# A change to a kernel

A Trainium2 kernel in Tile for eight cores. Each change is traced through the code before it is run; then its result is given, and at the end why.

## The inputs

From the reference program:

~~~python
D_MODEL = 1024
BATCH = 1
SEQ = 2048
DEPTH = 2
N_META = 16
BLOCK = 128
META_PAD = BLOCK - N_META
HEAD_DIM = 64
ROPE_THETA = 10000.0
NORM_EPS = 1e-6
NEG_INF = -1e30
SWA_HEADS = D_MODEL // (2 * HEAD_DIM)
SWA_KV_HEADS = SWA_HEADS // 4
SWA_GROUP = SWA_HEADS // SWA_KV_HEADS
SWA_WINDOW = 128
SWA_WIDTH = SWA_HEADS * HEAD_DIM
SWA_KV_WIDTH = SWA_KV_HEADS * HEAD_DIM
CONV_CHANNELS = D_MODEL // 2
CONV_WIDTH = 31
CONV_LN_EPS = 1e-5
SB_HEADS = D_MODEL // HEAD_DIM
SB_WIDTH = SB_HEADS * HEAD_DIM
AB_SPLITS = (SWA_WIDTH, SWA_KV_WIDTH, SWA_KV_WIDTH, SWA_WIDTH, 2 * CONV_CHANNELS, CONV_CHANNELS)
AB_IN = sum(AB_SPLITS)
AB_MIX = SWA_WIDTH + CONV_CHANNELS
SB_SPLITS = (SB_WIDTH, SB_WIDTH, SB_WIDTH, SB_WIDTH)
SB_IN = sum(SB_SPLITS)
N_EVEN = (DEPTH + 1) // 2
N_ODD = DEPTH // 2
kernel_name = "hybrid_swa_conformer_stickbreaking_trunk"
_drawn_inputs = setup_float32
def setup_float32(seed: int = 0) -> dict:
    key = jax.random.key(0)
    ks = jax.random.split(key, 16)
    f32 = jnp.float32
    nrm = lambda k, s: jax.random.normal(k, s, dtype=f32)
    return {
        "x": nrm(ks[0], (BATCH, SEQ, D_MODEL)),
        "meta_tokens": nrm(ks[1], (N_META, D_MODEL)),
        "ab_pre_norm": 1.0 + 0.05 * nrm(ks[2], (N_EVEN, D_MODEL)),
        "ab_w_in": nrm(ks[3], (N_EVEN, D_MODEL, AB_IN)) * D_MODEL ** -0.5,
        "ab_sinks": nrm(ks[4], (N_EVEN, SWA_HEADS)),
        "ab_conv_w": nrm(ks[5], (N_EVEN, CONV_WIDTH, CONV_CHANNELS)) * CONV_WIDTH ** -0.5,
        "ab_conv_b": 0.02 * nrm(ks[6], (N_EVEN, CONV_CHANNELS)),
        "ab_conv_ln_g": 1.0 + 0.05 * nrm(ks[7], (N_EVEN, CONV_CHANNELS)),
        "ab_conv_ln_b": 0.02 * nrm(ks[8], (N_EVEN, CONV_CHANNELS)),
        "ab_w_pw2": nrm(ks[9], (N_EVEN, CONV_CHANNELS, CONV_CHANNELS)) * CONV_CHANNELS ** -0.5,
        "ab_w_out": nrm(ks[10], (N_EVEN, AB_MIX, D_MODEL)) * AB_MIX ** -0.5,
        "ab_post_norm": 1.0 + 0.05 * nrm(ks[11], (N_EVEN, D_MODEL)),
        "sb_pre_norm": 1.0 + 0.05 * nrm(ks[12], (N_ODD, D_MODEL)),
        "sb_w_in": nrm(ks[13], (N_ODD, D_MODEL, SB_IN)) * D_MODEL ** -0.5,
        "sb_w_out": nrm(ks[14], (N_ODD, SB_WIDTH, D_MODEL)) * SB_WIDTH ** -0.5,
        "sb_post_norm": 1.0 + 0.05 * nrm(ks[15], (N_ODD, D_MODEL)),
    }
def setup_float32(seed=0):
    import zlib
    import numpy as np
    out = dict(_drawn_inputs(seed))
    spreads = {}
    factors = {'ab_sinks': 8.0, 'ab_conv_ln_b': 3.337}
    for name, (base, spread) in spreads.items():
        noise = np.random.default_rng([zlib.crc32(name.encode()), seed]).standard_normal(out[name].shape)
        drawn = base * np.exp(spread * noise) if base else spread * noise
        out[name] = __import__('jax').numpy.asarray(drawn.astype(out[name].dtype))
    for name, factor in factors.items():
        out[name] = (out[name] * factor).astype(out[name].dtype)
    return out
def setup_inputs():
    return {k: jnp.asarray(v).astype(jnp.bfloat16) for k, v in setup_float32(0).items()}
~~~

## The kernel

This version passes the check below.

~~~python
import numpy as np
import ml_dtypes
import concourse.bass as bass
import concourse.tile as tile
from concourse import mybir
from concourse.kernels.custom_comms.mesh import tile_mesh_allgather_device
from concourse.libnrt import PhysicalAddress
from concourse.replica_groups import get_dma_mask_from_physical, logical_to_physical_core_id
F32 = mybir.dt.float32
BF = mybir.dt.bfloat16
I32 = mybir.dt.int32
ACT = mybir.ActivationFunctionType
ALU = mybir.AluOpType
AX = mybir.AxisListType
GROUPS = [list(range(8))]
NEG = -1e30
def input_shard_spec():
    return {}
def _consts():
    bf = ml_dtypes.bfloat16
    half = 32
    inv = 10000.0 ** (-np.arange(half, dtype=np.float64) / half)
    rope = np.zeros((8, 128, 2, 400), np.float32)
    for r in range(8):
        pos = np.concatenate([16 + 256 * r - 128 + np.arange(384), np.arange(16)]).astype(np.float64)
        ang = inv[:, None] * pos[None, :]
        rope[r, :, 0] = np.tile(np.cos(ang), (4, 1))
        rope[r, :, 1] = np.tile(np.sin(ang), (4, 1))
    rot = np.zeros((128, 128), np.float32)
    for h in range(2):
        for i in range(32):
            rot[64 * h + i, 64 * h + 32 + i] = -1.0
            rot[64 * h + 32 + i, 64 * h + i] = 1.0
    qi = np.arange(128)[:, None]
    kj = np.arange(128)[None, :]
    m0 = np.zeros((8, 128, 2, 272), np.float32)
    m0[:, :, :, 16:144] = np.where(kj > qi, 0.0, NEG)[None, :, None]
    m0[:, :, :, 144:272] = np.where(kj <= qi, 0.0, NEG)[None, :, None]
    m0[0, :, 0, 16:144] = NEG
    mm = np.where(np.arange(16)[None, :] <= np.arange(16)[:, None], 0.0, NEG).astype(np.float32)
    pad = np.zeros((8, 128, 256), np.float32)
    for row in (0, 64):
        pad[0, row, 0:112] = -60000.0
        pad[0, row, 128:240] = -60000.0
    flag = np.zeros((8, 128, 2), np.float32)
    flag[1:, :, 0] = 1.0
    flag[0, :, 1] = 1.0
    cmask = np.zeros((128, 32), np.float32)
    cmask[np.arange(128), np.arange(128) % 32] = 0.5
    packa = np.zeros((128, 304), np.float32)
    packa[:, 0:128] = np.eye(128)
    packa[:, 128:256] = rot.T
    packa[:, 256:288] = cmask
    packa[0:16, 288:304] = mm
    packb = np.concatenate([rope.reshape(8, 128, 800), m0.reshape(8, 128, 544), flag, pad[:, :, 0:128]], axis=2)
    return dict(packa=packa.astype(bf), packb=packb.astype(bf))
def _peer(arm, rank):
    phys = logical_to_physical_core_id(arm.logical - arm.logical % 8 + rank)
    return PhysicalAddress.from_phys(phys), get_dma_mask_from_physical(arm.pa.phys, phys)
def _engines_from(arm, rank):
    phys = logical_to_physical_core_id(arm.logical - arm.logical % 8 + rank)
    return bin(get_dma_mask_from_physical(phys, arm.pa.phys)).count("1")
def kernel(tc, ins, outs):
    nc = tc.nc
    out = outs[0]
    C = _consts()
    cd = {k: nc.inline_tensor(v, name="k_" + k) for k, v in C.items()}
    pid = nc.partition_id()
    x = ins["x"]
    POOL, SP = mybir.EngineType.Pool, mybir.EngineType.SP
    gath_in = nc.dram_tensor("gath_in", [128, 2176], BF)
    gath = nc.dram_tensor("gath", [8, 128, 2176], BF)
    cwdram = nc.dram_tensor("cwdram", [4, 8, 512], BF)
    ubd = [nc.dram_tensor("ubd%d" % j, [256, 336], BF) for j in range(2)]
    og1 = nc.dram_tensor("og1", [8, 128, 1024], BF)
    import contextlib
    with contextlib.ExitStack() as st:
        cpool = st.enter_context(tc.sbuf_pool(name="const", bufs=1))
        keep = st.enter_context(tc.sbuf_pool(name="keep", bufs=1))
        psA = st.enter_context(tc.psum_pool(name="psA", bufs=2))
        psB = st.enter_context(tc.psum_pool(name="psB", bufs=1))
        psT = st.enter_context(tc.psum_pool(name="psT", bufs=1))
        xin = keep.tile([128, 3, 1024], BF, name="xin")
        xm = keep.tile([16, 1024], BF, name="xm")
        hstart = (pid * 256 + 1920) % 2048
        nc.sync.dma_start(out=xin[:, 1, :], in_=x[0, bass.ds(pid * 256, 128), :])
        nc.sync.dma_start(out=xin[:, 2, :], in_=x[0, bass.ds(pid * 256 + 128, 128), :])
        nc.sync.dma_start(out=xin[:, 0, :], in_=x[0, bass.ds(hstart, 128), :])
        packa = cpool.tile([128, 304], BF, name="packa")
        nc.scalar.dma_start(out=packa[:], in_=cd["packa"][:, :])
        ident, rotT, cmask, mm = packa[:, 0:128], packa[:, 128:256], packa[:, 256:288], packa[0:16, 288:304]
        vecs = cpool.tile([28, 128], BF, name="vecs")
        vl = [("ab_pre_norm", 8), ("ab_conv_b", 4), ("ab_conv_ln_g", 4), ("ab_conv_ln_b", 4), ("sb_pre_norm", 8)]
        vo = [0, 8, 12, 16, 20]
        nc.scalar.dma_start(out=vecs[0:8, :], in_=ins["ab_pre_norm"][0, :].rearrange("(c p) -> c p", p=128))
        nc.scalar.dma_start(out=xm[:], in_=ins["meta_tokens"][:, :])
        sink = cpool.tile([128, 8], BF, name="sink")
        nc.scalar.dma_start(out=sink[:], in_=ins["ab_sinks"][0, :].partition_broadcast(128))
        w_in_d = ins["ab_w_in"][0].rearrange("(c p) n -> p c n", p=128)
        l0 = contextlib.ExitStack()
        w0 = l0.enter_context(tc.sbuf_pool(name="w0", bufs=1))
        lw = contextlib.ExitStack()
        win = lw.enter_context(tc.sbuf_pool(name="win", bufs=1, side="right"))
        wq = win.tile([128, 8, 768], BF, name="wq")
        wglu = win.tile([128, 8, 1024], BF, name="wglu")
        wga = win.tile([128, 8, 512], BF, name="wga")
        wgb = win.tile([128, 8, 512], BF, name="wgb")
        packb = cpool.tile([128, 1474], BF, name="packb")
        nc.sync.dma_start(out=packb[:], in_=cd["packb"][bass.ds(pid, 1)].rearrange("o p a -> (o p) a"))
        rope = packb[:, 0:800].rearrange("p (a t) -> p a t", a=2)
        m0 = packb[:, 800:1344].rearrange("p (a t) -> p a t", a=2)
        pad = packb[:, 1346:1474]
        nc.sync.dma_start(out=wq[:], in_=w_in_d[:, :, 0:768])
        nc.sync.dma_start(out=wglu[:], in_=w_in_d[:, :, 1280:2304])
        cwr = cpool.tile([128, 4, 32], BF, name="cwr")
        nc.sync.dma_start(out=wga[:], in_=w_in_d[:, :, 768:1280])
        nc.sync.dma_start(out=wgb[:], in_=w_in_d[:, :, 2304:2816])
        wpw = w0.tile([128, 4, 512], BF, name="wpw")
        wo0 = w0.tile([128, 8, 1024], BF, name="wo0")
        gpost = cpool.tile([128, 2, 1024], BF, name="gpost")
        w1d = ins["sb_w_in"][0].rearrange("(c p) n -> p c n", p=128)
        mhalf = cpool.tile([128, 4], F32, name="mhalf")
        nc.gpsimd.memset(mhalf[:], -0.5)
        onesb = cpool.tile([128, 128], BF, name="onesb")
        nc.vector.memset(onesb[:], 1.0)
        onesf = cpool.tile([128, 128], F32, name="onesf")
        identf = cpool.tile([128, 128], F32, name="identf")
        flag = cpool.tile([128, 2], F32, name="flag")
        kT1 = keep.tile([128, 3, 8, 128], BF, name="kT1")
        v1 = keep.tile([128, 3, 1024], BF, name="v1")
        mt = keep.tile([128, 8, 128], BF, name="mt")
        vec = cpool.tile([128, 28], F32, name="vec")
        GAB, CB, LG, LB, GSB = 0, 8, 12, 16, 20
        def rstd_of(dst, ss, n, p=128):
            t = keep.tile([128, 4], F32, name="rs_tmp", tag="rs_tmp", bufs=4)
            nc.vector.tensor_scalar(t[:p, :n], ss, 1.0 / 1024, 1e-6, ALU.mult, ALU.add)
            nc.gpsimd.tensor_tensor(dst, t[:p, :n], mhalf[:p, :n], ALU.pow)
        a0 = l0.enter_context(tc.sbuf_pool(name="a0", bufs=1))
        hnT = a0.tile([128, 8, 400], BF, name="hnT")
        sq = a0.tile([128, 1024], BF, name="sq")
        ss0 = a0.tile([128, 4], F32, name="ss0")
        rs0 = a0.tile([128, 4], F32, name="rs0")
        nc.vector.memset(ss0[:], 1.0)
        def proj(ps, w, col, t0, t1, rhs=hnT):
            for c in range(8):
                nc.tensor.matmul(ps, w(c, col), rhs[:, c, t0:t1], start=(c == 0), stop=(c == 7))
        def w_lin(t):
            return lambda c, col: t[:, c, col:col + 128]
        qT = a0.tile([128, 4, 272], BF, name="qT")
        kT = a0.tile([128, 2, 400], BF, name="kT")
        def rope_out(dst, ps, t0, t1, n):
            qb = a0.tile([128, 400], BF, name="qb", tag="qb", bufs=2)
            nc.scalar.copy(qb[:, :n], ps)
            ps2 = psB.tile([128, 512], F32, name="ps2", tag="b")
            nc.tensor.matmul(ps2[:, :n], rotT, qb[:, :n], start=True, stop=True)
            t1_ = a0.tile([128, 400], BF, name="r1", tag="r1", bufs=2)
            t2_ = a0.tile([128, 400], BF, name="r2", tag="r2", bufs=2)
            nc.vector.tensor_tensor(t1_[:, :n], qb[:, :n], rope[:, 0, t0:t1], ALU.mult)
            nc.vector.tensor_tensor(t2_[:, :n], ps2[:, :n], rope[:, 1, t0:t1], ALU.mult)
            nc.vector.tensor_tensor(dst, t1_[:, :n], t2_[:, :n], ALU.add)
        ub = a0.tile([128, 4, 336], BF, name="ub")
        nc.vector.memset(ub[:, :, 286:316], 0.0)
        nc.vector.memset(ub[:, :, 332:336], 0.0)
        xs4 = a0.tile([128, 16, 330], BF, name="xs4")
        def f_q(i):
            ps = psA.tile([128, 512], F32, name="psq", tag="a")
            proj(ps[:, :272], w_lin(wq), 128 * i, 128, 400)
            rope_out(qT[:, i, :], ps[:, :272], 128, 400, 272)
        v0 = a0.tile([128, 4, 128], BF, name="v0")
        wkd = a0.tile([128, 8, 2, 2, 64], BF, name="wkd")
        xt = [(xin[:, 1, :], 128, 128), (xin[:, 2, :], 128, 256), (xm[:], 16, 384), (xin[:, 0, :], 128, 0)]
        ET = mybir.EngineType
        with tc.manual_schedule(engines={ET.PE, ET.DVE, ET.Pool, ET.Activation, ET.SP}):
            vps = psT.tile([128, 152], BF, name="vps", tag="t")
            nc.tensor.transpose(vps[:, 0:8], vecs[0:8, :], ident[0:8, 0:8])
            nc.vector.tensor_copy(vec[:, 0:8], vps[:, 0:8])
            for i, (t, p, c0) in enumerate(xt):
                nc.scalar.activation(sq[:p, :], t, ACT.Square, accum_out=ss0[:p, i:i + 1])
                rstd_of(rs0[:p, i:i + 1], ss0[:p, i:i + 1], 1, p)
            def x_out(i, tp):
                t, p, c0 = xt[i]
                nc.vector.tensor_tensor(hnT[:, 0:5, c0:c0 + p], tp[:, 0:5, :p], vec[:, GAB:GAB + 5].unsqueeze(2).to_broadcast([128, 5, p]), ALU.mult)
                for c in range(5, 8):
                    nc.scalar.activation(hnT[:, c, c0:c0 + p], tp[:, c, :p], ACT.Copy, scale=vec[:, GAB + c:GAB + c + 1])
            prev = None
            for i, (t, p, c0) in enumerate(xt):
                xn = a0.tile([128, 1024], BF, name="xn", tag="xn", bufs=2)
                nc.vector.tensor_scalar(xn[:p, :], t, rs0[:p, i:i + 1], None, ALU.mult)
                tp = psA.tile([128, 8, 128], BF, name="tp", tag="a")
                for c in range(8):
                    nc.tensor.transpose(tp[:, c, :p], xn[:p, 128 * c:128 * c + 128], ident[:p, :p])
                if prev:
                    x_out(i - 1, prev)
                prev = tp
            x_out(3, prev)
            nc.gpsimd.tensor_copy(wkd[:, :, :, 0, :], wq[:, :, 512:640].rearrange("p c (k d) -> p c k d", k=2))
            nc.vector.tensor_copy(wkd[:, :, :, 1, :], wq[:, :, 512:640].rearrange("p c (k d) -> p c k d", k=2))
            f_q(0)
            for k in range(2):
                ps = psA.tile([128, 512], F32, name="psk", tag="a")
                proj(ps[:, :400], lambda c, kk: wkd[:, c, kk].rearrange("p a d -> p (a d)"), k, 0, 400)
                rope_out(kT[:, k, :], ps[:, :400], 0, 400, 400)
            ps = psA.tile([128, 512], F32, name="psv", tag="a")
            for t in range(4):
                p = 128 if t < 3 else 16
                for c in range(8):
                    nc.tensor.matmul(ps[:p, 128 * t:128 * t + 128], hnT[:, c, 128 * t:128 * t + p], wq[:, c, 640:768], start=(c == 0), stop=(c == 7))
            nc.scalar.copy(v0[:, 0:3, :], ps[:, 0:384].rearrange("p (t d) -> p t d", t=3))
            nc.scalar.copy(v0[:16, 3, :], ps[:16, 384:512])
            for o, (k, n) in list(zip(vo, vl))[1:]:
                nc.scalar.dma_start(out=vecs[o:o + n, :], in_=ins[k][0, :].rearrange("(c p) -> c p", p=128))
            nc.scalar.dma_start(out=cwdram[:, 0:7, :], in_=ins["ab_conv_w"][0, 0:28].rearrange("(q s) c -> s q c", s=4))
            nc.scalar.dma_start(out=cwdram[0:3, 7, :], in_=ins["ab_conv_w"][0, 28:31])
            nc.scalar.dma_start(out=cwdram[3:4, 7, :], in_=ins["ab_conv_w"][0, 30:31])
            nc.sync.dma_start(out=wpw[:], in_=ins["ab_w_pw2"][0].rearrange("(c p) n -> p c n", p=128))
            nc.sync.dma_start(out=cwr[:], in_=cwdram[:, :, :].rearrange("s q (g c) -> (q g) s c", c=32))
            nc.sync.dma_start(out=wo0[:], in_=ins["ab_w_out"][0].rearrange("(c p) n -> p c n", p=128))
            for j, k in enumerate(("ab_post_norm", "sb_post_norm")):
                nc.sync.dma_start(out=gpost[:, j, :], in_=ins[k][0, :].partition_broadcast(128))
            nc.gpsimd.memset(onesf[:], 1.0)
            nc.gpsimd.memset(kT1[:, 0], 0.0)
            nc.gpsimd.memset(v1[:, 0], 0.0)
            nc.gpsimd.memset(mt[:], 0.0)
            nc.gpsimd.tensor_copy(identf[:], ident)
            nc.gpsimd.tensor_copy(flag[:], packb[:, 1344:1346])
        def f_vec():
            vps = psT.tile([128, 152], BF, name="vps", tag="t")
            nc.tensor.transpose(vps[:, 0:28], vecs[:], ident[0:28, 0:28])
            nc.vector.tensor_copy(vec[:, 8:28], vps[:, 8:28])
        def f_glu(i):
            psb = psA.tile([128, 512], F32, name="psgb", tag="a")
            proj(psb[:, :302], w_lin(wglu), 512 + 128 * i, 98, 400)
            tb = a0.tile([128, 302], BF, name="tb", tag="tb", bufs=2)
            nc.scalar.activation(tb[:], psb[:, :302], ACT.Tanh, scale=0.5)
            psa = psA.tile([128, 512], F32, name="psga", tag="a")
            proj(psa[:, :302], w_lin(wglu), 128 * i, 98, 400)
            nc.vector.scalar_tensor_tensor(ub[:, i, 0:286], tb[:, 0:286], 1.0, psa[:, 0:286], ALU.add, ALU.mult)
            nc.vector.scalar_tensor_tensor(ub[:, i, 316:332], tb[:, 286:302], 1.0, psa[:, 286:302], ALU.add, ALU.mult)
            if i % 2 == 1:
                j = i - 1
                nc.vector.tensor_scalar(ub[:, j:j + 2, 0:30], ub[:, j:j + 2, 0:30], flag[:, 0:1], None, ALU.mult)
                nc.vector.scalar_tensor_tensor(ub[:, j:j + 2, 14:30], ub[:, j:j + 2, 316:332], flag[:, 1:2], ub[:, j:j + 2, 14:30], ALU.mult, ALU.add)
                ud = ubd[j // 2]
                nc.sync.dma_start(out=ud[:, :].rearrange("(i p) t -> p i t", p=128), in_=ub[:, j:j + 2, :])
                for s in range(4):
                    nc.sync.dma_start(out=xs4[32 * s:32 * s + 32, 4 * j:4 * j + 8, :], in_=ud[:, s:s + 330].rearrange("(g c) t -> c g t", c=32))
        ga = a0.tile([128, 4, 272], BF, name="ga")
        gb = a0.tile([128, 4, 272], BF, name="gb")
        def f_gate(w, g, i):
            ps = psA.tile([128, 512], F32, name="psg", tag="a")
            proj(ps[:, :272], w_lin(w), 128 * i, 128, 400)
            tg = a0.tile([128, 272], BF, name="tg", tag="tg", bufs=2)
            nc.scalar.activation(tg[:], ps[:, :272], ACT.Tanh, scale=0.5)
            nc.vector.scalar_tensor_tensor(g[:, i, :], tg[:], 1.0, ps[:, :272], ALU.add, ALU.mult)
        mixT = a0.tile([128, 8, 272], BF, name="mixT")
        nsink = cpool.tile([128, 8], F32, name="nsink")
        nc.vector.tensor_scalar(nsink[:], sink[:], -1.0, None, ALU.mult)
        state = {}
        def at_a(i, qb):
            kv = i // 2
            np_ = 128 if qb < 2 else 16
            nk = 272 if qb < 2 else 16
            q0 = 128 * qb
            sc = psB.tile([128, 2, 512], F32, name="sc", tag="b2", bufs=2)
            for h in range(2):
                r = slice(64 * h, 64 * h + 64)
                nc.tensor.matmul(sc[:np_, h, 0:16], qT[r, i, q0:q0 + np_], kT[r, kv, 384:400], start=True, stop=(qb < 2), skip_group_check=True)
                if qb < 2:
                    nc.tensor.matmul(sc[:, h, 16:272], qT[r, i, q0:q0 + 128], kT[r, kv, q0:q0 + 256], start=True, stop=False, skip_group_check=True)
            for h in range(2):
                if qb < 2:
                    nc.tensor.matmul(sc[:, h, 16:272], ident, m0[:, qb, 16:272], start=False, stop=True, skip_group_check=True)
                else:
                    nc.tensor.matmul(sc[:16, h, 0:16], ident[0:16, 0:16], mm, start=False, stop=True, skip_group_check=True)
            nm = a0.tile([128, 2], F32, name="nm", tag="nm", bufs=3)
            nc.vector.tensor_reduce(nm[:np_], sc[:np_, :, 0:nk], AX.X, ALU.max, negate=True)
            m_ = a0.tile([128, 2], F32, name="m_", tag="m_", bufs=3)
            ns = nsink[:np_, 2 * i:2 * i + 2]
            nc.vector.scalar_tensor_tensor(m_[:np_], nm[:np_], 0.125, ns, ALU.mult, ALU.min)
            p_ = a0.tile([128, 2, 272], BF, name="p_", tag="p_", bufs=3)
            rsum = a0.tile([128, 4], F32, name="rsum", tag="rsum", bufs=3)
            dsk = a0.tile([128, 2], F32, name="dsk", tag="dsk", bufs=3)
            nc.vector.tensor_tensor(dsk[:np_], m_[:np_], ns, ALU.subtract)
            for h in range(2):
                nc.scalar.activation(p_[:np_, h, 0:nk], sc[:np_, h, 0:nk], ACT.Exp, bias=m_[:np_, h:h + 1], scale=0.125, accum_out=rsum[:np_, h:h + 1])
            nc.scalar.activation(rsum[:np_, 2:4], dsk[:np_], ACT.Exp)
            nc.vector.tensor_tensor(dsk[:np_], rsum[:np_, 0:2], rsum[:np_, 2:4], ALU.add)
            rd = a0.tile([128, 2], F32, name="rd", tag="rd", bufs=3)
            nc.vector.reciprocal(rd[:np_], dsk[:np_])
            for h in range(2):
                nc.vector.tensor_scalar(p_[:np_, h, 0:nk], p_[:np_, h, 0:nk], rd[:np_, h:h + 1], None, ALU.mult)
            state[i, qb] = p_
        def at_b(i, qb):
            p_ = state[i, qb]
            np_ = 128 if qb < 2 else 16
            tp = psT.tile([128, 2, 3, 128], BF, name="tpp", tag="t")
            pT = a0.tile([128, 2, 3, 128], BF, name="pT", tag="pT", bufs=2)
            for h in range(2):
                nc.tensor.transpose(tp[:16, h, 0, :np_], p_[:np_, h, 0:16], ident[:np_, :np_])
                if qb < 2:
                    nc.tensor.transpose(tp[:, h, 1, :], p_[:, h, 16:144], ident)
                    nc.tensor.transpose(tp[:, h, 2, :], p_[:, h, 144:272], ident)
            nc.scalar.copy(pT[:16, :, 0, :np_], tp[:16, :, 0, :np_])
            if qb < 2:
                nc.vector.tensor_copy(pT[:, :, 1:3, :], tp[:, :, 1:3, :])
            state[i, qb] = pT
        def at_c(i, qb):
            pT = state.pop((i, qb))
            vr = slice(64 * (i // 2), 64 * (i // 2) + 64)
            np_ = 128 if qb < 2 else 16
            q0 = 128 * qb
            o = psB.tile([128, 512], F32, name="o0", tag="b")
            for h in range(2):
                r = slice(64 * h, 64 * h + 64)
                nc.tensor.matmul(o[r, 0:np_], v0[0:16, 3, vr], pT[:16, h, 0, :np_], start=True, stop=(qb == 2))
                if qb < 2:
                    nc.tensor.matmul(o[r, 0:128], v0[:, qb, vr], pT[:, h, 1, :], start=False, stop=False)
                    nc.tensor.matmul(o[r, 0:128], v0[:, qb + 1, vr], pT[:, h, 2, :], start=False, stop=True)
            nc.vector.scalar_tensor_tensor(mixT[:, i, q0:q0 + np_], o[:, 0:np_], 0.5, ga[:, i, q0:q0 + np_], ALU.mult, ALU.mult)
        yb = a0.tile([128, 4, 272], BF, name="yb")
        cws = a0.tile([128, 8, 16], F32, name="cws")
        cwd = a0.tile([128, 16, 8, 32], BF, name="cwd")
        def f_cw():
            tpw = psT.tile([128, 128], BF, name="tpw", tag="t")
            nc.tensor.transpose(tpw[:], cwr[:].rearrange("p s c -> p (s c)"), ident)
            nc.scalar.copy(cws[:].rearrange("p q g -> p (q g)"), tpw[:])
            nc.gpsimd.memset(cws[96:128, 7, :], 0.0)
        def f_cwd(i):
            nc.gpsimd.tensor_tensor(
                cwd[:, 4 * i:4 * i + 4],
                cmask.unsqueeze(1).unsqueeze(1).to_broadcast([128, 4, 8, 32]),
                cws[:].rearrange("p q g -> p g q")[:, 4 * i:4 * i + 4].unsqueeze(3).to_broadcast([128, 4, 8, 32]), ALU.mult)
        def f_conv(i):
            ps = psA.tile([128, 512], F32, name="psc", tag="a")
            for q in range(8):
                for g in range(4):
                    nc.tensor.matmul(ps[32 * g:32 * g + 32, :302], cwd[:, 4 * i + g, q, :], xs4[:, 4 * i + g, 4 * q:4 * q + 302], start=(q == 0), stop=(q == 7), skip_group_check=True, tile_position=(0, 32 * g))
            nc.scalar.activation(yb[:, i, 0:256], ps[:, 0:256], ACT.Identity, bias=vec[:, CB + i:CB + i + 1])
            nc.scalar.activation(yb[:, i, 256:272], ps[:, 286:302], ACT.Identity, bias=vec[:, CB + i:CB + i + 1])
        mean = a0.tile([128, 272], BF, name="mean")
        xc = a0.tile([128, 4, 272], BF, name="xc")
        sqc = a0.tile([128, 4, 272], BF, name="sqc")
        c2 = a0.tile([128, 4, 272], BF, name="c2")
        def f_ln1():
            mps = psA.tile([128, 512], F32, name="mps", tag="a")
            for i in range(4):
                nc.tensor.matmul(mps[:, :272], onesb[:], yb[:, i, :], start=(i == 0), stop=(i == 3))
            nc.scalar.activation(mean[:], mps[:, :272], ACT.Copy, scale=1.0 / 512)
            nc.vector.tensor_tensor(xc[:], yb[:], mean[:].unsqueeze(1).to_broadcast([128, 4, 272]), ALU.subtract)
            nc.vector.tensor_tensor(sqc[:], xc[:], xc[:], ALU.mult)
        def f_ln2():
            vps2 = psB.tile([128, 512], F32, name="vps2", tag="b")
            for t in range(3):
                p = 128 if t < 2 else 16
                for i in range(4):
                    nc.tensor.matmul(vps2[:p, t:t + 1], sqc[:, i, 128 * t:128 * t + p], onesb[:, 0:1], start=(i == 0), stop=(i == 3))
            var = a0.tile([128, 4], F32, name="var")
            nc.gpsimd.memset(var[:], 1.0)
            nc.vector.tensor_scalar(var[:, 0:2], vps2[:, 0:2], 1.0 / 512, 1e-5, ALU.mult, ALU.add)
            nc.vector.tensor_scalar(var[:16, 2:3], vps2[:16, 2:3], 1.0 / 512, 1e-5, ALU.mult, ALU.add)
            rv = a0.tile([128, 4], F32, name="rv")
            nc.gpsimd.tensor_tensor(rv[:, 0:3], var[:, 0:3], mhalf[:, 0:3], ALU.pow)
            rb = psA.tile([128, 512], F32, name="rb", tag="a")
            for t in range(3):
                p = 128 if t < 2 else 16
                dg = a0.tile([128, 128], F32, name="dg", tag="dg", bufs=2)
                nc.vector.tensor_scalar(dg[:p, :p], identf[:p, :p], rv[:p, t:t + 1], None, ALU.mult)
                nc.tensor.matmul(rb[:, 128 * t:128 * t + p], onesf[:p, :], dg[:p, :p], start=True, stop=True)
            state["rb"] = rb
        def f_ln3():
            rb = state["rb"]
            nc.vector.tensor_tensor(xc[:], xc[:], rb[:, 0:272].unsqueeze(1).to_broadcast([128, 4, 272]), ALU.mult)
            for i in range(4):
                nc.vector.tensor_scalar(xc[:, i, :], xc[:, i, :], vec[:, LG + i:LG + i + 1], vec[:, LB + i:LB + i + 1], ALU.mult, ALU.add)
            for i in range(2):
                nc.scalar.activation(sqc[:, 2 * i:2 * i + 2], xc[:, 2 * i:2 * i + 2], ACT.Tanh, scale=0.5)
                nc.vector.scalar_tensor_tensor(c2[:, 2 * i:2 * i + 2], sqc[:, 2 * i:2 * i + 2], 1.0, xc[:, 2 * i:2 * i + 2], ALU.add, ALU.mult)
        def f_ln4():
            for j in range(4):
                ps = psA.tile([128, 512], F32, name="psp", tag="a")
                for i in range(4):
                    nc.tensor.matmul(ps[:, :272], wpw[:, i, 128 * j:128 * j + 128], c2[:, i, :], start=(i == 0), stop=(i == 3))
                nc.vector.scalar_tensor_tensor(mixT[:, 4 + j, :], ps[:, :272], 0.25, gb[:, j, :], ALU.mult, ALU.mult)
        ys = {}
        def wout0(t, cs):
            p = 128 if t < 2 else 16
            if t not in ys:
                ys[t] = psB.tile([128, 2, 512], F32, name="y", tag="b2", bufs=2)
            for n in range(2):
                for c in cs:
                    nc.tensor.matmul(ys[t][:p, n, :], mixT[:, c, 128 * t:128 * t + p], wo0[:, c, 512 * n:512 * n + 512], start=(c == 0), stop=(c == 7), skip_group_check=True)
        units = [(i, qb) for i in range(4) for qb in (0, 1, 2)]
        F = lambda f, *a: (lambda: f(*a))
        plan = {
            0: [F(f_glu, 0), F(f_q, 1)], 1: [F(f_glu, 1), F(f_gate, wga, ga, 0)], 2: [F(f_glu, 2), F(f_q, 2)], 3: [F(f_glu, 3)],
            4: [F(f_gate, wga, ga, 1), F(f_q, 3)], 5: [F(f_conv, 0)], 6: [F(f_conv, 1), F(f_gate, wga, ga, 2)], 7: [F(f_conv, 2)], 8: [F(f_conv, 3), F(f_gate, wga, ga, 3)],
            9: [F(f_ln1), F(f_gate, wgb, gb, 0)], 10: [F(f_gate, wgb, gb, 1)], 11: [F(f_ln2), F(f_gate, wgb, gb, 2)],
            12: [F(f_ln3), F(f_gate, wgb, gb, 3)],
        }
        with tc.manual_schedule(engines={mybir.EngineType.PE}):
            for n in range(len(units) + 3):
                todo = plan.get(n, [])
                if n < len(units):
                    at_a(*units[n])
                if n == 2:
                    f_vec()
                    f_cw()
                    for i in range(4):
                        f_cwd(i)
                for f in todo[0:1]:
                    f()
                if 2 <= n <= len(units) + 1:
                    at_b(*units[n - 2])
                for f in todo[1:]:
                    f()
                if n >= 3:
                    at_c(*units[n - 3])
        lw.close()
        wl1 = st.enter_context(tc.sbuf_pool(name="wl1", bufs=1, side="right", reuse_waits="tile"))
        w1 = [wl1.tile([128, 8, 1024], BF, name="w1_%d" % j) for j in range(3)]
        for j in (1, 0, 2):
            nc.sync.dma_start(out=w1[j][:], in_=w1d[:, :, 1024 * j:1024 * (j + 1)])
        wout0(1, range(4))
        f_ln4()
        wout0(0, range(4))
        h1 = keep.tile([128, 2, 1024], F32, name="h1")
        h1nT = keep.tile([128, 8, 272], BF, name="h1nT")
        st1 = keep.tile([128, 16], F32, name="st1")
        hds = {}
        def n_a(t):
            p = 128 if t < 2 else 16
            y = ys[t][:p].rearrange("p a b -> p (a b)")
            sqt = a0.tile([128, 1024], BF, name="sqt", tag="sqt", bufs=2)
            nc.scalar.activation(sqt[:p], y, ACT.Square, accum_out=st1[:p, 4 * t:4 * t + 1])
            rstd_of(st1[:p, 4 * t + 1:4 * t + 2], st1[:p, 4 * t:4 * t + 1], 1, p)
        def n_b(t):
            p = 128 if t < 2 else 16
            y = ys[t][:p].rearrange("p a b -> p (a b)")
            yg = a0.tile([128, 1024], F32, name="yg", tag="yg", bufs=2)
            nc.vector.scalar_tensor_tensor(yg[:p], y, st1[:p, 4 * t + 1:4 * t + 2], gpost[:p, 0, :], ALU.mult, ALU.mult)
            xs = xin[:, 1 + t, :] if t < 2 else xm[:]
            if t < 2:
                hd = h1[:, t, :]
            else:
                hm = a0.tile([16, 1024], F32, name="hm")
                hd = hm[:]
            nc.vector.tensor_tensor(hd, yg[:p], xs, ALU.add)
            hds[t] = hd
            sqt = a0.tile([128, 1024], BF, name="sqt", tag="sqt", bufs=2)
            nc.scalar.activation(sqt[:p], hd, ACT.Square, accum_out=st1[:p, 4 * t + 2:4 * t + 3])
            rstd_of(st1[:p, 4 * t + 3:4 * t + 4], st1[:p, 4 * t + 2:4 * t + 3], 1, p)
        def n_c(t):
            p = 128 if t < 2 else 16
            hn = a0.tile([128, 1024], BF, name="hn", tag="hn", bufs=2)
            nc.scalar.activation(hn[:p], hds[t], ACT.Copy, scale=st1[:p, 4 * t + 3:4 * t + 4])
            tp = psT.tile([128, 8, 128], BF, name="tp1", tag="t")
            for c in range(8):
                nc.tensor.transpose(tp[:, c, :p], hn[:p, 128 * c:128 * c + 128], ident[:p, :p])
            nc.vector.tensor_tensor(h1nT[:, :, 128 * t:128 * t + p], tp[:, :, :p], vec[:, GSB:GSB + 8].unsqueeze(2).to_broadcast([128, 8, p]), ALU.mult)
        wout0(1, range(4, 8))
        n_a(1)
        wout0(0, range(4, 8))
        n_a(0)
        n_b(1)
        n_b(0)
        n_c(1)
        n_c(0)
        dummy = keep.tile([1, 1], F32, name="dummy")
        nc.scalar.activation(dummy[:], h1[0:1, 0, 0:1], ACT.Sigmoid)
        wout0(2, range(8))
        n_a(2)
        n_b(2)
        n_c(2)
        nc.vector.tensor_scalar(mt[:, :, 112:128], h1nT[:, :, 256:272], flag[:, 1:2], None, ALU.mult)
        l0.close()
        wl3 = st.enter_context(tc.sbuf_pool(name="wl3", bufs=1))
        wg1 = wl3.tile([128, 8, 1024], BF, name="wg1")
        nc.sync.dma_start(out=wg1[:], in_=w1d[:, :, 3072:4096])
        wo1 = wl3.tile([128, 8, 1024], BF, name="wo1")
        nc.sync.dma_start(out=wo1[:], in_=ins["sb_w_out"][0].rearrange("(c p) n -> p c n", p=128))
        a1 = st.enter_context(tc.sbuf_pool(name="a1", bufs=1))
        qT1 = a1.tile([128, 8, 256], BF, name="qT1")
        gT1 = a1.tile([128, 8, 256], BF, name="gT1")
        one_c = a1.tile([128, 4, 257], BF, name="one_c")
        nc.gpsimd.memset(one_c[:], 0.0)
        nc.gpsimd.memset(one_c[:, :, 256:257], 1.0)
        wts = []
        for b in range(3):
            wt = a1.tile([128, 4, 257], F32, name="wt%d" % b)
            nc.gpsimd.memset(wt[:, :, 256:257], 0.0)
            wts.append(wt)
        def kown(i, t):
            ps = psA.tile([128, 512], F32, name="psk1", tag="a")
            proj(ps[:, :128], w_lin(w1[1]), 128 * i, 128 * t, 128 * t + 128, h1nT)
            nc.scalar.copy(kT1[:, 1 + t, i, :], ps[:, :128])
        def qown(i):
            ps = psA.tile([128, 512], F32, name="psq1", tag="a")
            proj(ps[:, :256], w_lin(w1[0]), 128 * i, 0, 256, h1nT)
            nc.scalar.copy(qT1[:, i, :], ps[:, :256])
        def vown(t):
            for n in range(2):
                ps = psA.tile([128, 512], F32, name="psv1", tag="a")
                for c in range(8):
                    nc.tensor.matmul(ps[:], h1nT[:, c, 128 * t:128 * t + 128], w1[2][:, c, 512 * n:512 * n + 512], start=(c == 0), stop=(c == 7))
                nc.scalar.copy(v1[:, 1 + t, 512 * n:512 * n + 512], ps[:])
        def gproj(i):
            ps = psA.tile([128, 512], F32, name="psg1", tag="a")
            proj(ps[:, :256], w_lin(wg1), 128 * i, 0, 256, h1nT)
            sg = a1.tile([128, 256], BF, name="sg", tag="sg", bufs=2)
            nc.scalar.activation(sg[:], ps[:, :256], ACT.Sigmoid)
            nc.vector.tensor_tensor(gT1[:, i, :], sg[:], ps[:, :256], ALU.mult)
        def kmeta():
            ps = psA.tile([128, 512], F32, name="pskm", tag="a")
            for i in range(8):
                proj(ps[:, 16 * i:16 * i + 16], w_lin(w1[1]), 128 * i, 112, 128, mt)
            kx = kT1[:, 0, :, 112:128]
            nc.vector.tensor_tensor(kx, kx, ps[:, 0:128].rearrange("p (i t) -> p i t", i=8), ALU.add)
        def vmeta():
            ps = psA.tile([128, 512], F32, name="psvm", tag="a")
            for i in range(8):
                proj(ps[:, 16 * i:16 * i + 16], w_lin(w1[2]), 128 * i, 112, 128, mt)
            vt = a1.tile([128, 8, 128], BF, name="vt")
            nc.gpsimd.memset(vt[:], 0.0)
            nc.scalar.copy(vt[:, :, 112:128], ps[:, 0:128].rearrange("p (i t) -> p i t", i=8))
            tp = psT.tile([128, 8, 128], BF, name="tpv", tag="t")
            for i in range(8):
                nc.tensor.transpose(tp[:, i, :], vt[:, i, :], ident)
            nc.vector.tensor_tensor(v1[:, 0], v1[:, 0], tp[:].rearrange("p i t -> p (i t)"), ALU.add)
        pl = a1.tile([128, 2, 16], F32, name="pl")
        avs = {}
        cnt = [0]
        og0 = a1.tile([128, 8, 1024], BF, name="og0")
        def sb_a(g, qb):
            z = psB.tile([128, 4, 256], F32, name="z", tag="b2", bufs=2)
            for hh in range(4):
                i, r = 2 * g + hh % 2, slice(64 * (hh // 2), 64 * (hh // 2) + 64)
                nc.tensor.matmul(z[:, hh, :], qT1[r, i, 128 * qb:128 * qb + 128], kT1[r, qb:qb + 2, i, :], start=True, stop=(qb == 1), skip_group_check=True)
                if qb == 0:
                    nc.tensor.matmul(z[:, hh, 0:128], onesb[r, :], pad[r, :], start=False, stop=True, skip_group_check=True)
            w = wts[cnt[0] % 3]
            cnt[0] += 1
            nc.scalar.activation(w[:, :, 0:256], z[:], ACT.Sigmoid, scale=-0.125)
            nc.gpsimd.affine_select(out=w[:, :, 128:256], in_=w[:, :, 128:256], pattern=[[0, 4], [-1, 128]], compare_op=ALU.is_gt, fill=1.0, base=0, channel_multiplier=1)
            P = a1.tile([128, 4, 257], F32, name="P", tag="P", bufs=2)
            flat = lambda t: t[:].rearrange("p a t -> p (a t)")[:, ::-1]
            nc.vector.tensor_tensor_scan(flat(P), flat(w), flat(one_c), 1.0, ALU.mult, ALU.add)
            a_ = a1.tile([128, 4, 256], BF, name="a_", tag="a_", bufs=3)
            nc.vector.tensor_tensor(a_[:], P[:, :, 1:257], P[:, :, 0:256], ALU.subtract)
            nc.gpsimd.tensor_copy(pl[:, qb, 4 * g:4 * g + 4], P[:, :, 0])
            avs[g, qb] = a_
        def sb_b(g, qb):
            a_ = avs[g, qb]
            tp = psT.tile([128, 4, 2, 128], BF, name="tpa", tag="t")
            for hh in range(4):
                for b in range(2):
                    nc.tensor.transpose(tp[:, hh, b, :], a_[:, hh, 128 * b:128 * b + 128], ident)
            aT = a1.tile([128, 4, 2, 128], BF, name="aT", tag="aT", bufs=5)
            nc.scalar.copy(aT[:], tp[:])
            avs[g, qb] = aT
        mix1 = a1.tile([128, 8, 256], BF, name="mix1")
        def sb_c(g, qb):
            aT = avs.pop((g, qb))
            o = psB.tile([128, 2, 128], F32, name="o1", tag="b")
            for ii in range(2):
                i = 2 * g + ii
                for hh in range(2):
                    r = slice(64 * hh, 64 * hh + 64)
                    for b in range(2):
                        nc.tensor.matmul(o[r, ii, :], v1[:, qb + b, 128 * i + 64 * hh:128 * i + 64 * hh + 64], aT[:, 2 * hh + ii, b, :], start=(b == 0), stop=(b == 1), skip_group_check=True)
            nc.vector.tensor_tensor(mix1[:, 2 * g:2 * g + 2, 128 * qb:128 * qb + 128], o[:], gT1[:, 2 * g:2 * g + 2, 128 * qb:128 * qb + 128], ALU.mult)
        with tc.collective(replica_groups=GROUPS, shared_outs=[kT1[:, 0], v1[:, 0]], sems=2, alternate_barrier_sems=True) as cc:
            def send_halo(sem, dst, src):
                for arm in tc.SwitchCoreId([POOL], n=128):
                    r = arm.logical % 8
                    if r < 7:
                        pa, mask = _peer(arm, r + 1)
                        cc.remote_dma(dst, src, remote_sem=sem, pid=pa.pnc, routing_id=pa.rid, dma_engine_mask=mask)
                    else:
                        cc.wait_entry_barrier(synchronizes=[dst])
                    if r > 0:
                        cc.wait_inc(sem, _engines_from(arm, r - 1), acquire=[dst])
            for i in range(8):
                kown(i, 1)
            send_halo(cc.sems[0], kT1[:, 0].rearrange("p i t -> p (i t)"), kT1[:, 2].rearrange("p i t -> p (i t)"))
            for i in range(8):
                qown(i)
                kown(i, 0)
                if i % 2:
                    sb_a(i // 2, 1)
            kmeta()
            sb_a(0, 0)
            vown(1)
            send_halo(cc.sems[1], v1[:, 0], v1[:, 2])
        sb_b(0, 1)
        sb_b(1, 1)
        sb_a(1, 0)
        vown(0)
        sb_b(2, 1)
        sb_b(3, 1)
        nc.sync.dma_start(out=gath_in[:, :], in_=h1nT[:].rearrange("p c t -> p (c t)"))
        tile_mesh_allgather_device(tc, gath[:, :, :], gath_in[:, :], replica_groups=GROUPS)
        def wout1(t):
            y = psB.tile([128, 2, 512], F32, name="y1", tag="b2", bufs=2)
            for n in range(2):
                for c in range(8):
                    nc.tensor.matmul(y[:, n, :], mix1[:, c, 128 * t:128 * t + 128], wo1[:, c, 512 * n:512 * n + 512], start=(c == 0), stop=(c == 7))
            sqt = a1.tile([128, 1024], BF, name="sqt1", tag="sqt1", bufs=1)
            ssf = a1.tile([128, 2], F32, name="ssf", tag="ssf", bufs=2)
            yf = y[:].rearrange("p a b -> p (a b)")
            nc.scalar.activation(sqt[:], yf, ACT.Square, accum_out=ssf[:, 0:1])
            rstd_of(ssf[:, 1:2], ssf[:, 0:1], 1)
            yg = a1.tile([128, 1024], F32, name="yg1", tag="yg1", bufs=1)
            nc.vector.scalar_tensor_tensor(yg[:], yf, ssf[:, 1:2], gpost[:, 1, :], ALU.mult, ALU.mult)
            ot = a1.tile([128, 1024], BF, name="ot", tag="ot", bufs=2)
            nc.vector.tensor_tensor(ot[:], yg[:], h1[:, t, :], ALU.add)
            return ot
        with tc.collective(replica_groups=GROUPS, shared_outs=[og0[:], og1[:, :, :]], sems=2) as cc:
            def collect(t, ot):
                land = (og0[:], og1[:, :, :].rearrange("r p d -> p r d"))[t]
                slot = (lambda r: og0[:, r, :], lambda r: og1[r])[t]
                for arm in tc.SwitchCoreId([POOL, SP], n=128):
                    r = arm.logical % 8
                    if r:
                        pa, mask = _peer(arm, 0)
                        cc.remote_dma(slot(r), ot[:], remote_sem=cc.sems[t], pid=pa.pnc, routing_id=pa.rid, dma_engine_mask=mask)
                    else:
                        cc.wait_entry_barrier(synchronizes=[land])
                        cc.wait_inc(cc.sems[t], sum(_engines_from(arm, s) for s in range(1, 8)), acquire=[land])
                        dst = out[0].rearrange("(r t p) d -> t p r d", t=2, p=128)[t]
                        nc.sync.dma_start(out=dst[:, 0, :], in_=ot[:])
                        nc.sync.dma_start(out=dst[:, 1:8, :], in_=land[:, 1:8, :])
            sb_a(2, 0)
            for i in range(4):
                gproj(i)
            vmeta()
            for g in range(2):
                sb_c(g, 1)
            sb_b(0, 0)
            sb_a(3, 0)
            for i in range(4, 8):
                gproj(i)
            for g in range(2, 4):
                sb_c(g, 1)
            sb_b(1, 0)
            ot1 = wout1(1)
            collect(1, ot1)
            for g in range(4):
                if g > 1:
                    sb_b(g, 0)
                sb_c(g, 0)
            ot0 = wout1(0)
            collect(0, ot0)
~~~

## The check

Each version is built for the chip and then run in the instruction-level simulator with its race detector on. The run must end, and the outputs must be finite and agree with the reference within bounds. A version can fail by a data race, a semaphore race, a deadlock, NaN or inf, wrong values, a read of memory that it has not written, or a refusal by the build. The simulator fills memory that was never written with NaN and refuses most reads of bytes that still belong to an earlier tile. Tile gives a tile its slot at its first write; tiles of one tag take their slots in the order in which the code first writes them, while other ready work may be reordered; a deadlock over slots is found when the kernel is built.

## Change 1, to the kernel above

~~~diff
--- before.py
+++ after.py
@@ -14,6 +14,7 @@
 AX = mybir.AxisListType
 GROUPS = [list(range(8))]
 NEG = -1e30
+LEFT = 2.0 ** -36
 def input_shard_spec():
     return {}
 def _consts():
@@ -40,8 +41,8 @@
     mm = np.where(np.arange(16)[None, :] <= np.arange(16)[:, None], 0.0, NEG).astype(np.float32)
     pad = np.zeros((8, 128, 256), np.float32)
     for row in (0, 64):
-        pad[0, row, 0:112] = -60000.0
-        pad[0, row, 128:240] = -60000.0
+        pad[0, row, 0:112] = -1e9
+        pad[0, row, 128:240] = -1e9
     flag = np.zeros((8, 128, 2), np.float32)
     flag[1:, :, 0] = 1.0
     flag[0, :, 1] = 1.0
@@ -53,7 +54,12 @@
     packa[:, 256:288] = cmask
     packa[0:16, 288:304] = mm
     packb = np.concatenate([rope.reshape(8, 128, 800), m0.reshape(8, 128, 544), flag, pad[:, :, 0:128]], axis=2)
-    return dict(packa=packa.astype(bf), packb=packb.astype(bf))
+    fbias = np.zeros((8, 8, 128, 2), np.float32)
+    for r in range(8):
+        for c in range(8):
+            for u in range(2):
+                fbias[r, c, :, u] = 0.0 if 2 * c + u <= 2 * r - 2 else 1e9
+    return dict(fbias=fbias.reshape(64, 128, 2), packa=packa.astype(bf), packb=packb.astype(bf))
 def _peer(arm, rank):
     phys = logical_to_physical_core_id(arm.logical - arm.logical % 8 + rank)
     return PhysicalAddress.from_phys(phys), get_dma_mask_from_physical(arm.pa.phys, phys)
@@ -519,7 +525,7 @@
             ps = psA.tile([128, 512], F32, name="psvm", tag="a")
             for i in range(8):
                 proj(ps[:, 16 * i:16 * i + 16], w_lin(w1[2]), 128 * i, 112, 128, mt)
-            vt = a1.tile([128, 8, 128], BF, name="vt")
+            vt = a1.tile([128, 8, 128], BF, name="vt", tag="vt")
             nc.gpsimd.memset(vt[:], 0.0)
             nc.scalar.copy(vt[:, :, 112:128], ps[:, 0:128].rearrange("p (i t) -> p i t", i=8))
             tp = psT.tile([128, 8, 128], BF, name="tpv", tag="t")
@@ -529,6 +535,85 @@
         pl = a1.tile([128, 2, 16], F32, name="pl")
         avs = {}
         cnt = [0]
+        fl = a1.tile([128, 4], F32, name="fl")
+        fli = a1.tile([1, 2], I32, name="fli")
+        def older_keys(qb):
+            nc.vector.tensor_reduce(fl[:, qb:qb + 1], pl[:, qb, :], AX.X, ALU.max)
+            if qb == 0:
+                nc.vector.tensor_tensor(fl[:, 0:1], fl[:, 0:1], flag[:, 0:1], ALU.mult)
+            nc.vector.tensor_scalar(fl[:, 2 + qb:3 + qb], fl[:, qb:qb + 1], LEFT, None, ALU.is_gt)
+            fp = psT.tile([1, 1], F32, name="fp", tag="t")
+            nc.tensor.matmul(fp[:], fl[:, 2 + qb:3 + qb], onesf[:, 0:1], start=True, stop=True)
+            nc.vector.tensor_copy(fli[:, qb:qb + 1], fp[:])
+            some = nc.values_load(fli[0:1, qb:qb + 1], min_val=0, max_val=128)
+            qs = slice(128 * qb, 128 * qb + 128)
+            def keys(K, V, nk, bias, pads=False):
+                n1 = nk + 1
+                for g in range(4):
+                    z = psB.tile([128, 4, 256], F32, name="zf", tag="b2", bufs=2)
+                    for hh in range(4):
+                        i, r = 2 * g + hh % 2, slice(64 * (hh // 2), 64 * (hh // 2) + 64)
+                        nc.tensor.matmul(z[:, hh, :nk], qT1[r, i, qs], K[r, i, :], start=True, stop=not pads, skip_group_check=True)
+                        if pads:
+                            nc.tensor.matmul(z[:, hh, :nk], onesb[r, :], pad[r, :], start=False, stop=True, skip_group_check=True)
+                    w = a1.tile([128, 4 * 257], F32, name="wf", tag="P", bufs=2)[:, 0:4 * n1]
+                    P = a1.tile([128, 4 * 257], F32, name="Pf", tag="P", bufs=2)[:, 0:4 * n1]
+                    d = a1.tile([128, 1024], F32, name="df", tag="yg1", bufs=1)[:, 0:4 * n1]
+                    w4, P4, d4 = (t.rearrange("p (a t) -> p a t", a=4) for t in (w, P, d))
+                    nc.vector.memset(w, 0.0)
+                    nc.scalar.activation(w4[:, :, 0:nk], z[:, :, 0:nk], ACT.Sigmoid, scale=-0.125, bias=bias)
+                    nc.vector.memset(d, 0.0)
+                    left = pl[:, qb, 4 * g:4 * g + 4]
+                    nc.vector.tensor_copy(d4[:, :, nk], left)
+                    nc.vector.tensor_tensor_scan(P[:, ::-1], w[:, ::-1], d[:, ::-1], 1.0, ALU.mult, ALU.add)
+                    nc.vector.tensor_copy(left, P4[:, :, 0])
+                    a_ = a1.tile([128, 4, 256], BF, name="af", tag="a_", bufs=3)
+                    nc.vector.tensor_tensor(a_[:, :, 0:nk], P4[:, :, 1:n1], P4[:, :, 0:nk], ALU.subtract)
+                    tp = psT.tile([128, 4, 128], BF, name="tpf", tag="t")
+                    for hh in range(4):
+                        nc.tensor.transpose(tp[:nk, hh, :], a_[:, hh, 0:nk], ident)
+                    aT = a1.tile([128, 4, 128], BF, name="aTf", tag="sg", bufs=2)
+                    nc.scalar.copy(aT[:nk], tp[:nk])
+                    o = psB.tile([128, 2, 128], F32, name="of", tag="b")
+                    for ii in range(2):
+                        for hh in range(2):
+                            c0 = 128 * (2 * g + ii) + 64 * hh
+                            nc.tensor.matmul(o[64 * hh:64 * hh + 64, ii, :], V[:nk, c0:c0 + 64], aT[:nk, 2 * hh + ii, :], start=True, stop=True, skip_group_check=True)
+                    t_ = a1.tile([128, 2, 128], F32, name="tf", tag="tf")
+                    nc.vector.tensor_tensor(t_[:], o[:], gT1[:, 2 * g:2 * g + 2, qs], ALU.mult)
+                    m = mix1[:, 2 * g:2 * g + 2, qs]
+                    nc.vector.tensor_tensor(m, m, t_[:], ALU.add)
+            def kv(h, nk):
+                K = a1.tile([128, 8, 128], BF, name="Kf", tag="sqt1", bufs=1)
+                V = a1.tile([128, 1024], BF, name="Vf", tag="Vf", bufs=1)
+                for i in range(8):
+                    ps = psA.tile([128, 512], F32, name="pskf", tag="a")
+                    for c in range(8):
+                        nc.tensor.matmul(ps[:, :nk], w1[1][:, c, 128 * i:128 * i + 128], h[:, c, :], start=(c == 0), stop=(c == 7))
+                    nc.scalar.copy(K[:, i, :nk], ps[:, :nk])
+                for n in range(2):
+                    ps = psA.tile([128, 512], F32, name="psvf", tag="a")
+                    for c in range(8):
+                        nc.tensor.matmul(ps[:nk, :], h[:, c, :], w1[2][:, c, 512 * n:512 * n + 512], start=(c == 0), stop=(c == 7))
+                    nc.scalar.copy(V[:nk, 512 * n:512 * n + 512], ps[:nk, :])
+                return K[:, :, :nk], V
+            with tc.If(some > 0):
+                zb = a1.tile([128, 4], F32, name="zb", tag="zb")
+                nc.vector.memset(zb[:, 0:1], 0.0)
+                nc.vector.tensor_scalar(zb[:, 1:2], flag[:, 1:2], 1e9, None, ALU.mult)
+                if qb == 1:
+                    keys(kT1[:, 0], v1[:, 0], 128, zb[:, 0:1], pads=True)
+                with tc.For_i(0, 8, 1) as j:
+                    c = 7 - j
+                    fb = a1.tile([128, 2], F32, name="fb", tag="fb")
+                    nc.sync.dma_start(out=fb[:], in_=cd["fbias"][bass.ds(pid * 8 + c, 1)].rearrange("o p u -> (o p) u"))
+                    for u in (1, 0):
+                        h = a1.tile([128, 8, 128], BF, name="hf", tag="vt")
+                        nc.sync.dma_start(out=h[:], in_=gath[bass.ds(c, 1)].rearrange("o p (c t) -> (o p) c t", c=8)[:, :, 128 * u:128 * u + 128])
+                        K, V = kv(h, 128)
+                        keys(K, V, 128, fb[:, u:u + 1])
+                K, V = kv(h1nT[:, :, 256:272], 16)
+                keys(K, V, 16, zb[:, 1:2])
         og0 = a1.tile([128, 8, 1024], BF, name="og0")
         def sb_a(g, qb):
             z = psB.tile([128, 4, 256], F32, name="z", tag="b2", bufs=2)
@@ -642,11 +727,13 @@
             for g in range(2, 4):
                 sb_c(g, 1)
             sb_b(1, 0)
+            older_keys(1)
             ot1 = wout1(1)
             collect(1, ot1)
             for g in range(4):
                 if g > 1:
                     sb_b(g, 0)
                 sb_c(g, 0)
+            older_keys(0)
             ot0 = wout1(0)
             collect(0, ot0)
~~~

### Trace

1. The hunks in order.
 - `LEFT = 2.0 ** -36` is a new constant.
 - `pad` goes from -60000 to -1e9.
 - `fbias`, fp32 `[64,128,2]`, becomes an inline DRAM tensor.
 - `vt` gets an explicit tag `"vt"`.
 - `older_keys(qb)` is added. It has tiles `fl`, `fli`, `zb`, `fb`, `tf`, `Vf`, and it shares tags `P`, `yg1`, `a_`, `sg`, `sqt1`, `vt`, PSUM tags `b2`, `t`, `b`, `a`. It contains a `tc.If` with a `For_i` over `gath`.
 - `older_keys(1)` is called after `sb_b(1, 0)`, and `older_keys(0)` after the last `sb_c(g, 0)`.

2. Pad. Does -1e9 break a sum or the sigmoid? `onesb[r, :]` against `pad[r, :]` contracts 64 rows, of which one (0 or 64) is nonzero on core 0. The logit is about -1e9, and times -0.125 it gives 1.25e8, so the sigmoid is 1 and the key is skipped. The value is finite in bf16. Closed.

3. Space. Growth exceeds 4 KiB, so the layer-1 total is added with 32 B padding per tile.
 - const: 608+256+32+2976+256+4096+32+256+512+512+32+128+32 = 9728.
 - keep: 6144+2048+6144+6144+2048+128+8192+4352+64+32 = 35296.
 - `wl1` is 49152 and `wl3` is 32768.
 - a1, old tiles: `qT1` 4096, `gT1` 4096, `one_c` 2080, `wt` 12384, `vt` 2048, `pl` 128, `og0` 16384, `P` 8256, `a_` 6144, `aT` 10240, `mix1` 4096, `sqt1` 2048, `ssf` 64, `yg1` 4096, `ot` 4096 = 80256.
 - a1, `sg` now sized by `aTf`: 2 x 1024 = 2048.
 - a1, new: `Vf` 2048, `tf` 1024, four small tiles 128. The a1 total is 85504.
 - Sum: 9728+35296+49152+32768+85504 = 212448. The Trainium skill's SBUF page gives 224 - 16, about 208 KiB, usable. About 400 B remain. It fits narrowly; an unseen allocation in a helper would change that.

4. The count. `tensor_reduce` over `pl[:, qb, :]` gives `[128,1]`. All 16 entries were written by `sb_a(g, qb)` for g = 0..3: for qb 1 inside the first collective, and for qb 0 up to `sb_a(3, 0)`. Is_gt gives 0/1; the matmul of `[128,1]` by `onesf[:, 0:1]` gives `[1,1]`, at most 128. VectorE copies PSUM to int32 SBUF. `onesf` was memset in layer 0. Legal and written.

5. Coverage of keys. `sb_a(g, 1)` read `kT1[r, 1:3]`, blocks 2r and 2r+1. `older_keys(1)` first takes `kT1[:, 0]`, block 2r-1, then c = 7..0 with u = 1, 0.
 - The mask passes 2c+u <= 2r-2. On r = 3: c=7 blocks 15, 14 get 1e9; c=2, u=1 is 5 > 4, masked; c=2, u=0 is 4, kept; the last, c=0, u=0, is kept. Block 5 is the halo already used.
 - For qb 0, `sb_a` used the halo and block 2r, so older starts at 2r-2.
 - Then the 16 meta keys come with bias `flag[:, 1] * 1e9`: 0 on r > 0, masked on r = 0, where `kT1[:, 0, :, 112:128]` already holds them. For qb 0 on core 0 `flag[:, 0]` is 0, so the block is skipped, nothing being left. Each key is used once, newest first.

6. The scan. n1 = 129, width 516; `df` has 1024 columns, so no overrun; for meta n1 = 17, width 68. Reversed, each group of four starts at column nk with w = 0 and d = left, so P = left; then P = w*P. Differences P[j+1] - P[j] give weights. Column 0 goes back to `pl`. A masked w = 1 gives weight 0. The memset of `w` precedes the activation that overwrites 0:nk, and column nk stays 0. Every column read is written.

7. PSUM. `zf` is two banks: hh 0,1 in one, hh 2,3 in the other. Rows 0:64 serve hh 0,1 and rows 64:128 serve hh 2,3, so no two row tiles share a bank. With pads, each hh finishes its pair before the next `start=True` clears the bits of the bank, so clearing harms nothing (the Trainium skill's PSUM page: only bits are cleared). `of` groups are single matmuls. `tpf[:nk]` and `aTf[:nk]` match `V[:nk]`.

8. Head mapping. `zf` hh uses i = 2g + hh%2 and half hh//2. The output reads `aT[:nk, 2*hh + ii]` with V column 128*(2g+ii)+64*hh: index 2*hh+ii has half hh and i = 2g+ii. Consistent.

9. `mix1`. Are all columns written before the add? Before `older_keys(1)`, `sb_c(g, 1)` ran for g 0,1 and 2,3. Before `older_keys(0)`, `sb_c(g, 0)` ran for all four. `wout1(t)` follows each. `m` is read and written in place elementwise, with aligned indices. Closed.

10. Slots of `a_`, bufs 3. At `older_keys(1)`, `a_` of (2,0) and (3,0) are live until later `sb_b`. Does `af` deadlock? (0,0) and (1,0) were transposed earlier, so one slot is free; each `af` is transposed before the next `af` is written. Slots come from a free pool, so one slot cycles. A fixed rotation would deadlock; the documented allocator is not one. For tag `P`, `wf` and `Pf` take both slots: the earlier `sb_a` P tiles are done, and the next `wf` needs the old `wf`, read by the scan. `Kf`, `Vf`, `hf` with one slot each: the second `kv` waits for the readers in the first `keys`, which need nothing from the second. `aT` is not touched. PSUM tag `t`: `fp` is freed by its copy. No cycle.

11. `gath`. `gath_in` is `[128, 8*272]` as `(c t)`; the load rearranges with c=8, t=272 and takes 128u:128u+128, so blocks 2c+u match. The allgather was issued before the second collective, and its write to `gath` is a tracked DRAM access. Its body is not printed; whether its output is registered rests on that helper, which takes `gath[:, :, :]` as destination. Index c = 7 - j runs 7..0; pid*8+c reaches 63 of 64.

12. Control flow. The branch may differ between cores. Does a skipped block leave a peer waiting? Nothing in the block is a remote send, a barrier between cores or `cc.wait_inc`; `collect` follows outside it on every core. The loop resets semaphores at the back edge; peers may meanwhile raise `cc.sems[1]` on core 0. Those belong to the collective rather than to the loop, so no printed line clears them. `ot1` is not allocated until after.

13. Legality. The DMAs touch only DRAM and SBUF; GpSimd gets no PSUM operand; scan inputs both start at partition 0; `V` matmul outputs are 512 fp32, one bank. `h1nT[:, :, 256:272]` is written by `n_c(2)` on every core. Closed.

14. Weighing. No fault follows from a printed line. The residual risks are the margin of about 400 B, the free-slot choice for `af`, and dynamic control flow inside a collective. The riskiest new access is the read of `gath` in the loop, closed by the preceding `tile_mesh_allgather_device(tc, gath[:, :, :], ...)`, whose write Tile tracks. The forecast is a pass.

Verdict before the run: it passes the check (chance of passing: 73 in 100).

### Result

The version deadlocked.

~~~text
concourse.bass_interp.DeadlockException: Deadlock detected!
Tile af_2764 (needed by I-2742, BassTileConditionalBlock from kernel.py::600) is waiting for a slot of tag 'a_' of pool 'a1' (bufs=3); only 2 of that tag's slots are held (by a__2466, a__2641), but this control-flow block can't start until as many are free as its body uses.
If the tiles on a line above must be live at the same time, raise bufs= for their tag or give some of them another tag.
Core 0, ins I-3583, InstMatmult from kernel.py::691 deadlocked waiting for instruction I-3488, InstTensorTensor from kernel.py::585 to complete in instruction I-3583
Core 0, ins I-3583, InstMatmult from kernel.py::691 deadlocked waiting for instruction I-3552, InstMatmult from kernel.py::556 to start in instruction I-3583
Core 0, ins I-3584, InstMatmult from kernel.py::691 deadlocked waiting for instruction I-3488, InstTensorTensor from kernel.py::585 to complete in instruction I-3584
Core 0, ins I-3584, InstMatmult from kernel.py::691 deadlocked waiting for instruction I-3583, InstMatmult from kernel.py::691 to start in instruction I-3584
Core 0, ins I-3584, InstMatmult from kernel.py::691 deadlocked waiting for instruction I-3552, InstMatmult from kernel.py::556 to start in instruction I-3584
Core 0, ins I-3585, InstMatmult from kernel.py::691 deadlocked waiting for instruction I-3584, InstMatmult from kernel.py::691 to start in instruction I-3585
Core 0, ins I-3586, InstMatmult from kernel.py::691 deadlocked waiting for instruction I-3585, I
~~~

## Trying a fix

The message says that line 600, `with tc.If(some > 0):`, cannot start: `af` needs tag `a_`, bufs=3, and two slots are held. At `older_keys(1)` the holders are likely the tiles of `sb_a(2, 0)` and `sb_a(3, 0)`, whose transposes in `sb_b` stand after that call. The block must find all slots its body uses free, and one is not enough; step 10 let one slot cycle. The `sb_b` calls also share PSUM tag `t` with the block, so they stay behind it. Line 691, `wout1`, then waits for the `mix1` add of line 585. The list is cut off. The call of `older_keys(1)` sets it off. One repair is to free both slots before the block. An own tag for `af` as printed needs 2048 B, against about 400 B left; moving `sb_b(2, 0)` and `sb_b(3, 0)` ahead needs none.

~~~diff
--- before.py
+++ after.py
@@ -727,11 +727,10 @@
             for g in range(2, 4):
                 sb_c(g, 1)
-            sb_b(1, 0)
+            for g in range(1, 4):
+                sb_b(g, 0)
             older_keys(1)
             ot1 = wout1(1)
             collect(1, ot1)
             for g in range(4):
-                if g > 1:
-                    sb_b(g, 0)
                 sb_c(g, 0)
             older_keys(0)
~~~

All three `a_` slots are free at both blocks. The four `aT` tiles of qb 0 fit in bufs=5, because `sb_c(g, 1)` has consumed the earlier ones. Every other tag shared with the block has had its last reader before it, at both calls. No tile is added, so the margin of about 400 B stands. What remains is the first real run of the branch and loop inside the collective, which the deadlock hid. Chance of passing: 76 in 100.

The patched version passed the check.

The pass confirms that with `sb_b(2, 0)` and `sb_b(3, 0)` ahead of `older_keys(1)` both blocks find their slots; the patched version was not run on a chip. The patch cures the fault for the check and keeps all of the change. It gives up having those transposes and copies follow `collect(1, ot1)`. The pass does not show that any core entered the branch, which the forecast calls its "first real run".

## Why change 1 failed

The deciding rule comes from the message: a control-flow block starts only when as many slots of a tag are free as its body uses, so that number is at least two here. Before the change no block borrowed `"a_"`, and each tile took its slot singly, so two waiting tiles harmed nothing.

On a chip. The build stops while the instructions are being ordered, so no program exists and nothing reaches a chip.

The trace in hindsight. Step 10 reached the right place and closed it wrongly: "each `af` is transposed before the next `af` is written. Slots come from a free pool, so one slot cycles."

It treated the body of `tc.If` as straight-line code, where a slot is handed out at each first write. A block is ordered as one discrete unit, so its slots must be free before it starts. The trace never counted how many `"a_"` slots the body asks for against the single free one, though it had already listed (2,0) and (3,0) as live until later `sb_b` calls.

The printed code shows that the block borrows the tag and that `sb_b(g, 0)` for `g > 1` comes after it. How many free slots a block demands is stated only by the message.

"PSUM tag `t`: `fp` is freed by its copy. No cycle." also missed that this tag's order pins those transposes behind the block. The patched version puts them in front of the block, in the order of tag `t` as well.

To carry over. When a `tc.If` or `For_i` body borrows a tag from outside, list the outside tiles of that tag live at the block's start and released only after it. The remaining slots must cover what the body uses as one unit, not one tile at a time.
